# Two-layer conditioned trunk with retention heads and an MLP

A Trainium2 kernel in raw Bass, and a series of changes to it. Each change is traced through the code, then its result is given.

The kernel runs two layers over 512 tokens with a width of 1024, and each engine has its own instruction stream, ordered against the others only by semaphores. The sync engine streams weight units into the four slots of `w_raw` and modulation rows into the four slots of `ada_raw`, and it reuses a slot once `w_lo_done` or `ada_done` shows that the old contents were consumed. The scalar engine copies each weight unit into a high part, the vector or pool engine subtracts it to get a low part, and the tensor engine forms three products per block in PSUM. The vector engine also reduces the modulation rows pair by pair into `mod`, guarded by `ada_in`, `ada_done` and `mod_added`, and adds gated residuals into `x`. Waits name absolute counts, inside the loops computed from indices such as the layer, step and slot.

## The inputs

The reference program's inputs, by name, type and shape:

~~~text
x: float32 [1, 512, 1024]
c: float32 [1, 1024]
norm1_g: float32 [2, 1024]
w_in: float32 [2, 1024, 3584]
conv_w: float32 [2, 3, 512]
ret_norm_g: float32 [2, 512]
w_out: float32 [2, 1024, 1024]
norm2_g: float32 [2, 1024]
w_up: float32 [2, 1024, 4096]
w_down: float32 [2, 4096, 1024]
w_ada: float32 [2, 1024, 6144]
b_ada: float32 [2, 6144]
final_g: float32 [1024]
~~~

## The kernel

This version passes the check below. Parts that the changes do not touch are left out, as marked.

~~~python
from contextlib import ExitStack
import concourse.bass as bass
from concourse import mybir
P = 128
D = 1024
T = 512
DEPTH = 2
KT = D // P
HEADS = 4
EPS = 1e-6
SLOTS = 4
UNITS = 100
STEPS = UNITS // SLOTS
MODS = 6 * KT
TOKEN_TILES = T // P
HALVES = (slice(0, T // 2), slice(T // 2, T))
WHOLE = slice(0, T)
HALVES_D = (slice(0, D // 2), slice(D // 2, D))
SQ_MIX, SQ_MLP = 4 + 2 * 4, 2 * KT
SQ = SQ_MIX + SQ_MLP
FIRST_MODS = 2 * KT
CHUNK = 4
CHUNKS = 4 * KT // CHUNK
PAIRS = 13
EARLY, ADAS = 12, MODS
U_V, U_QK, U_HEAD, U_OUT = 0, 4, 12, 28
U_UP = 36
U_PLAIN, U_PAIR, U_LAST = 40, 48, 96
EA_QK, EA_HEAD, EA_UP, EA_PAIR = 0, 8, 16, 22
EA = EA_PAIR + 3 * PAIRS
ED_HEAD, ED_OUT, ED_DOWN = 0, 8, 20
ED_LAST = ED_DOWN + 7 * KT
ED = ED_LAST + 2 * KT
XS_H, XS_Y, XS_H2, XS_U = 0, 16, 24, 40
XS = 72
C_G1, C_G2, C_CONV, C_RET = 0, 8, 16, 28
PARAMS = 32
# ... lines 38 to 40 left out
ALU = mybir.AluOpType
ACT = mybir.ActivationFunctionType
AX_X = mybir.AxisListType.X
def trunk(nc, xT, c_cols, weights, ada, params, bias, final_g, identity, tables, outT):
    with ExitStack() as ctx:
        def sb(name, shape, dt=F32):
            return ctx.enter_context(nc.sbuf_tensor(name, shape, dt))
        def sem(name):
            return ctx.enter_context(nc.semaphore(name))
# ... lines 50 to 133 left out
        ps = ctx.enter_context(nc.psum_tensor("ps", [P, 8, T], F32))
        S_BANK = (4, 5, 6, 6)
        S_COL = (0, 0, 0, 256)
        S_AT = (0, 512, 896, 1152)
        STAT, RMS, O = 4, 5, 7
        OUT_BANK = ((6, 7, 0, 1), (2, 3, 6, 7))
        QK_BANK = (4, 5, 2, 3)
        LAST_BANK = ((0, 1, 2, 3, 6, 7, 0, 1), (2, 3, 6, 7, 2, 3, 6, 7))
# ... lines 142 to 188 left out
        conv_step = sem("conv_step")
        gate_step = sem("gate_step")
        rsq_ready = sem("rsq_ready")
        out_ready, out_done = sem("out_ready"), sem("out_done")
        block = ctx.enter_context(nc.Block())
        def below(value, limit, size=1):
            return nc.s_assert_within(value, 0, limit - size,
                                      skip_runtime_bounds_check_because="under If(l < DEPTH - 1) or If(h < HEADS - 1)")
        @block.sync
        def _(sp):
            def load_weight(l, step, j):
                u = l * UNITS + step * SLOTS + (SLOTS + j)
                sp.wait_ge(w_lo_done, u + 1)
                sp.dma_start(w_raw[:, j, :], weights[bass.ds(below(u, DEPTH * UNITS), 1), :, :].rearrange("a p n -> p (a n)")
                             ).then_inc(w_in[j], 16)
            def load_ada(b, slot, since):
                sp.wait_ge(ada_done, b + (SLOTS - since + 1))
                sp.dma_start(ada_raw[:, slot, :],
                             ada[bass.ds(below(b + FIRST_MODS, DEPTH * MODS), 1), :, :].rearrange("a p n -> p (a n)")
                             ).then_inc(ada_in[slot], 16)
            def load_step(l, step, adas, b, since=SLOTS):
                for j in range(SLOTS):
                    load_weight(l, step, j)
                    for a in range(j * adas // SLOTS, (j + 1) * adas // SLOTS):
                        load_ada(b + a, a % since, since)
            sp.dma_start(c_col[:, 0, :], c_cols).then_inc(c_in, 16)
            sp.dma_start(ident[:], identity).then_inc(c_in, 16)
            def load_x(i):
                sp.dma_start(x[:, 4 * i:4 * i + 4, :], xT[4 * i:4 * i + 4, :, :].rearrange("k p t -> p k t")
                             ).then_inc(x_in[i], 16)
            def load_shift(k):
                sp.dma_start(arena[:, 2 * k, :], ada[2 * k, :, :]).then_inc(sh_in[k], 16)
            def load_scale(k):
                sp.dma_start(arena[:, 2 * k + 1, :], ada[2 * k + 1, :, :]).then_inc(sc_in[k], 16)
            load_x(0)
            sp.dma_start(bia[:], bias).then_inc(par_in, 16)
            sp.dma_start(par[:], params).then_inc(par_in, 16)
            load_x(1)
            load_scale(0)
            load_shift(0)
            for j in range(SLOTS):
                sp.dma_start(w_raw[:, j, :], weights[j, :, :]).then_inc(w_in[j], 16)
                if j == 1:
                    load_scale(1)
            for k in range(1, KT):
                load_shift(k)
                if k + 1 < KT:
                    load_scale(k + 1)
            sp.dma_start(fin_g[:], final_g).then_inc(fin_in, 16)
            sp.wait_ge(w_lo_done, 2 * SLOTS)
            with sp.Fori(0, DEPTH) as l:
                b0 = l * MODS
                for j in range(SLOTS):
                    load_weight(l, 0, j)
                with sp.If(l < 1):
                    at = slice(HEADS * T, HEADS * T + 2 * T)
                    sp.dma_start(tab[:, at], tables[:, at]).then_inc(rope_in, 16)
                for j in range(SLOTS):
                    load_ada(b0 + j, j, SLOTS)
                at = slice(0, HEADS * T)
                sp.dma_start(tab[:, at], tables[:, at]).then_inc(decay_in, 16)
                load_step(l, 1, 4, b0 + 4)
                load_step(l, 2, 4, b0 + 8)
                with sp.Fori(0, HEADS) as i:
                    load_step(l, i + 3, 2, b0 + i * 2 + 12, since=2)
                for j in range(SLOTS):
                    load_weight(l, 7, j)
                    load_ada(b0 + (20 + j), j, 2 if j < 2 else SLOTS)
                for j in range(SLOTS):
                    load_ada(b0 + (24 + j), j, SLOTS)
                for j in range(SLOTS):
                    load_weight(l, 8, j)
                    if j < 2:
                        load_ada(b0 + (28 + j), j, SLOTS)
                for j in range(2):
                    load_ada(b0 + (30 + j), j, 2)
                load_step(l, 9, 0, 0)
                load_step(l, 10, 0, 0)
                with sp.Fori(0, 3) as i:
                    for q in range(4):
                        def rows():
                            with sp.If(l < DEPTH - 1):
                                for a in range(2):
                                    load_ada(b0 + i * 6 + (32 + 2 * q + a), a, 2)
                        load_step(l, i * 4 + (11 + q), 0, 0)
                        if q < 2:
                            rows()
                        if q == 2:
                            with sp.If(i < 2):
                                rows()
                load_step(l, 23, 0, 0)
                with sp.If(l < DEPTH - 1):
                    load_step(l, 24, 0, 0)
            for half, at in enumerate(HALVES):
                for k in range(0, KT, 2):
                    sp.wait_ge(out_ready, half * KT + k + 2)
                    sp.dma_start(outT[k:k + 2, :, at].rearrange("k p t -> p k t"), x[:, k:k + 2, at]
                                 ).then_inc(out_done, 16)
            sp.wait_ge(out_done, 16 * KT)
        @block.tensor
        def _(pe):
            def three(bank, j, k, hi, lo, first, last, at=WHOLE):
                out, hi, lo = ps[:, bank, at], hi[:, at], lo[:, at]
                wh, wl = w_hi[:, j, k * P:(k + 1) * P], w_lo[:, j, k * P:(k + 1) * P]
                nc.tensor.matmul(out, wh, hi, start=first, stop=False, skip_group_check=True)
                nc.tensor.matmul(out, wh, lo, start=False, stop=False, skip_group_check=True)
                return nc.tensor.matmul(out, wl, hi, start=False, stop=last, skip_group_check=True)
            def unit(u, j, bank, hi, lo, k0=0, first=True, last=True):
                pe.wait_ge(w_lo_done, u + (SLOTS + 1))
                for k in range(KT):
                    mm = three(bank, j, k, hi[:, k0 + k, :], lo[:, k0 + k, :], first and k == 0, last and k == KT - 1)
                mm.then_inc(pe_unit, 1)
            def unit_half(j, bank, half, hi, lo, k0=0, first=True, last=True):
                for k in range(KT):
                    mm = three(bank, j, k, hi[:, k0 + k, :], lo[:, k0 + k, :], first and k == 0, last and k == KT - 1,
                               HALVES[half])
                if half:
                    mm.then_inc(pe_unit, 1)
                elif last:
                    mm.then_inc(pe_half, 1)
            def mean_squares(n, half, added, tiles=2):
                pe.wait_ge(ssum_added, added + 2)
                for t in range(half * 2, half * 2 + tiles):
                    mm = nc.tensor.matmul(ps[:, STAT, t:t + 1], ssum[:, t * P:(t + 1) * P], mean_d[:],
                                          start=True, stop=True, skip_group_check=True)
                mm.then_inc(stat_ps, 1)
            def spread(n, half, at):
                pe.wait_ge(norm_r, n * 4 + half * 2)
                nc.tensor.matmul(ps[:, RMS, at], ones[:], ssum[:, at], start=True, stop=True).then_inc(rinv_ps, 1)
            def v_tile(k, t, units, start, last, own=False):
                a, b = units
                out = ps[:, t, a * P:b * P].rearrange("p (a n) -> p a n", n=P)
# ... lines 321 to 415 left out
            def pair(u, l, p, evac):
# ... lines 417 to 447 left out
                product(C12, s_hi[:, S4, :], s_lo[:, S4, :], lambda k: h_hi[:, 4 + k, HALVES[1]],
                        lambda k: h_lo[:, 4 + k, HALVES[1]]).then_inc(pe_unit, 2)
            pe.sem_inc(pe_unit, SLOTS)
            pe.sem_inc(o_ps, 1)
# ... lines 452 to 460 left out
            pe.wait_ge(mean_ready, 1)
            pe.wait_ge(w_lo_done, 2 * SLOTS)
            for k in range(KT):
                pe.wait_ge(xs_lo, 2 * k + 2)
                if k < KT - 1:
                    for t in range(TOKEN_TILES):
                        v_tile(k, t, (0, SLOTS), k == 0, False)
            v_end(KT - 1, range(TOKEN_TILES))
            with pe.Fori(0, DEPTH) as l:
                u0, ea, ed, xs = l * UNITS, l * EA, l * ED, l * XS
                for j in range(2 * SLOTS):
                    if j in (2, 3):
                        pe.wait_ge(v_centered, l * TOKEN_TILES + j)
                    elif j >= SLOTS:
                        pe.wait_ge(evac_act, ea + (EA_QK + j - SLOTS + 1))
                    unit(u0 + (U_QK + j), j % SLOTS, QK_BANK[j % SLOTS], h_hi, h_lo)
                with pe.Fori(0, HEADS) as h:
                    uh = u0 + h * SLOTS + U_HEAD
                    pe.wait_ge(evac_act, ea + h * 2 + (EA_HEAD - 1))
                    unit(uh, 0, 0, h_hi, h_lo)
                    pe.wait_ge(cur_ready, l * HEADS + h + 1)
                    pe.wait_ge(qk_split, l * HEADS + h + 1)
# ... lines 483 to 493 left out
                    nc.tensor.matmul(ps[:, S_BANK[3], S_COL[3]:S_COL[3] + P], k_last[:],
                                     qkT[:, bass.ds(h * 2, 1), 3 * P:T].rearrange("p a t -> p (a t)"),
                                     start=False, stop=True, skip_group_check=True).then_inc(s_ps, 1)
                    pe.wait_ge(evac_act, ea + h * 2 + EA_HEAD)
                    unit(uh + 1, 1, 1, h_hi, h_lo)
# ... lines 499 to 552 left out
                for half in range(2):
                    for j in range(SLOTS):
                        if half == 0:
                            pe.wait_ge(w_lo_done, u0 + (U_LAST + j + SLOTS + 1))
                        down_half(j, half, ed + (2 + ED_LAST))
                        if half and j == 0:
                            mean_squares(n, 0, added + KT)
                        if half and j == 1:
                            spread(n, 0, HALVES[0])
                with pe.If(l < DEPTH - 1):
                    v_step(u0 + UNITS, xs + XS, n, added + SQ_MLP)
            mean_squares(2 * DEPTH, 1, DEPTH * SQ)
            pe.wait_ge(out_ready, KT)
            spread(2 * DEPTH, 1, HALVES[1])
        @block.scalar
        def _(act):
            def split_hi(l, step, j, cols=slice(0, D)):
                u = l * UNITS + step * SLOTS + (SLOTS + j)
                act.wait_ge(w_in[j], (l * STEPS + step) * 16 + 32)
                act.wait_ge(pe_unit, u + 1)
                nc.scalar.copy(w_hi[:, j, cols], w_raw[:, j, cols]).then_inc(w_hi_done, 1)
            def pe_has(l, u):
                act.wait_ge(pe_unit, l * UNITS + u + (SLOTS + 1))
            def qk_high(l, h):
                act.wait_ge(rope_done, l * 8 + h * 2 + 4)
# ... lines 578 to 580 left out
            def norm_root(n, half, tiles=2):
                act.wait_ge(stat_ps, n * 2 + half)
                t = slice(half * 2, half * 2 + 2) if tiles == 2 else slice(0, tiles)
                nc.scalar.activation(std[:, t], ps[:, STAT, t], ACT.Sqrt, bias=eps[:, 0:1]).then_inc(norm_std, 1)
# ... lines 585 to 593 left out
            def between(l, step, n, which, squares):
                def tiles(*ks):
                    for k in ks:
                        high(n, which, 0, k)
                squares(0)
                norm_root(n, 0)
                if which:
                    split_hi(l, step, 0)
                    split_hi(l, step, 1)
                tiles(0, 1)
                squares(1)
                tiles(2, 3)
                squares(2)
                tiles(4)
                split_hi(l, step, 2)
                tiles(5, 6)
                squares(3)
                tiles(7)
                split_hi(l, step, 3)
                norm_root(n, 1)
                for k in range(KT):
                    high(n, which, 1, k)
# ... lines 616 to 633 left out
            def first_shift(k):
                act.wait_ge(sh_product, k)
                nc.scalar.activation(arena[:, 2 * k, :], arena[:, 2 * k, :], ACT.Identity,
                                     accum_out=sh_sum[:, k:k + 1]).then_inc(sh_summed, 1)
                act.wait_ge(sh_summed, k + 1)
                nc.scalar.activation(mod[:, 2 * k:2 * k + 1], sh_sum[:, k:k + 1], ACT.Identity,
                                     bias=bia[:, 2 * k:2 * k + 1]).then_inc(sh_ready, 1)
# ... lines 641 to 653 left out
            first_split(2)
            first_split(3)
            first_high(0)
            for k in range(1, KT):
                first_shift(k)
                first_high(k)
            with act.Fori(0, DEPTH) as l:
                for j in range(SLOTS):
                    if j < 2:
                        act.wait_ge(w_in[j], l * (STEPS * 16) + 32)
                        act.wait_ge(pe_unit, l * U_LAST + (SLOTS + j + 1))
                        nc.scalar.copy(w_hi[:, j, :], w_raw[:, j, :]).then_inc(w_hi_done, 1)
                    else:
                        split_hi(l, 0, j)
                with act.If(l > 0):
                    act.wait_ge(evac_dve, l * ED + 2)
                    for i in range(2):
                        nc.scalar.copy(ps[:, 6 + i, :], c_act[:, HALVES_D[i]]).then_inc(c_ready, 1)
                for i in range(2):
                    for j in range(SLOTS):
                        bank = QK_BANK[j]
# ... lines 675 to 677 left out
                        nc.scalar.copy(buf_b[64:128, j % 2, :], ps[0:64, bank, :])
                        nc.scalar.copy(buf_a[:, j % 2, :], ps[:, bank, :]).then_inc(evac_act, 1)
                        split_hi(l, i + 1, j)
                        if i == 1 and j == 1:
                            qk_high(l, 0)
                with act.Fori(0, HEADS) as h:
                    n = l * HEADS + h
                    pe_has(l, h * 4 + U_HEAD)
                    nc.scalar.activation(egr[:], ps[:, 0, :], ACT.Exp, scale=-1.0)
                    nc.scalar.copy(gr[:], ps[:, 0, :]).then_inc(evac_act, 1)
                    split_hi(l, h + 3, 0)
                    pe_has(l, h * 4 + (U_HEAD + 1))
                    nc.scalar.copy(cc, ps[:, 1, :]).then_inc(evac_act, 1)
                    split_hi(l, h + 3, 1)
                    act.wait_ge(rope_done, l * 8 + 10)
# ... lines 693 to 749 left out
                def pair_step(i, q):
                    p, step = i * 4 + q, i * 4 + (10 + q)
                    evac = i * 12 + (EA_PAIR + 3 * q)
                    tile = 2 * q + 6
                    def pair_has(count):
                        act.wait_ge(pair_ps, l * (6 * PAIRS) + i * 24 + (6 * q + count))
                    pair_has(1)
                    nc.scalar.copy(ps[:, C12, HALVES[0]], ps[:, C11, HALVES[0]]).then_inc(pair_copied, 1)
                    pair_has(2)
                    nc.scalar.copy(buf_a[:, 1, HALVES[0]], ps[:, M7, HALVES[0]]).then_inc(pair_copied, 1)
                    pair_has(3)
                    nc.scalar.copy(ps[:, C21, HALVES[0]], ps[:, C12, HALVES[0]]).then_inc(pair_copied, 1)
                    pair_has(4)
                    nc.scalar.activation(buf_a[:, 0, HALVES[0]], ps[:, C11, HALVES[0]], ACT.Relu).then_inc(evac_act, 1)
                    pair_has(5)
                    nc.scalar.copy(buf_a[:, 1, HALVES[1]], ps[:, C12, HALVES[0]]).then_inc(pair_copied, 1)
                    split_hi(l, step, 3)
                    def next_high(*which):
                        for at, index in which:
                            s_high(p + 1, at, index)
                    if q < 4:
                        next_high((S3, 1), (S1, 2), (S2, 3))
                    else:
                        with act.If(i < 2):
                            next_high((S3, 1), (S1, 2), (S2, 3))
                    pe_has(l, i * 16 + (U_PAIR + 4 * q - 3))
                    nc.scalar.activation(buf_a[:, 0, HALVES[1]], ps[:, C12, HALVES[0]], ACT.Relu
                                         ).then_inc(evac_act, 1)
                    split_hi(l, step + 1, 0)
                    u_square(tile, i * 8, evac + 2)
                    act.wait_ge(c2_added, l * (2 * PAIRS) + i * 8 + (2 * q + 6))
                    nc.scalar.activation(buf_a[:, 1, :], buf_a[:, 1, :], ACT.Relu).then_inc(evac_act, 1)
                    split_hi(l, step + 1, 1, slice(T, D) if q < 4 else slice(0, D))
                    u_high(tile, i * 8, tile % 8)
                    u_square(tile + 1, i * 8, evac + 3)
                    if q < 4:
                        next_high((S4, 4))
                    else:
                        with act.If(i < 2):
                            next_high((S4, 4))
                    u_high(tile + 1, i * 8, tile % 8 + 1)
                    split_hi(l, step + 1, 2)
                pair_step(0, 0)
                with act.Fori(0, 3) as i:
                    for q in range(1, 5):
                        pair_step(i, q)
                split_hi(l, 23, 3)
                with act.If(l < DEPTH - 1):
                    for j in range(2):
                        act.wait_ge(w_in[j], (l * STEPS + 24) * 16 + 32)
                        pe_has(l, U_LAST - 3)
                        nc.scalar.copy(v_hi[:, j, :], w_raw[:, j, :]).then_inc(w_hi_done, 1)
                added = l * SQ + SQ_MIX
                def down_square(half, m):
                    act.wait_ge(evac_dve, l * ED + (2 + ED_LAST + half * KT + m + 1))
                    square(added, half * KT + m, x[:, m, HALVES[half]], HALVES[half])
                def down_squares(j):
                    down_square(1, 2 * j)
                    down_square(1, 2 * j + 1)
                for m in range(KT):
                    down_square(0, m)
                with act.If(l < DEPTH - 1):
                    between(l, 24, l * 2 + 2, 0, down_squares)
                with act.If(l > DEPTH - 2):
                    down_squares(0)
                    norm_root(l * 2 + 2, 0)
                    for j in range(1, SLOTS):
                        down_squares(j)
                    norm_root(l * 2 + 2, 1)
        @block.vector
        def _(dve):
            def split_lo(l, step, j, cols=slice(0, D)):
                dve.wait_ge(w_hi_done, l * UNITS + step * SLOTS + (SLOTS + j + 1))
                nc.vector.tensor_tensor(w_lo[:, j, cols], w_raw[:, j, cols], w_hi[:, j, cols].bitcast(F32), ALU.subtract
                                        ).then_inc(w_lo_done, 1)
            def pe_has(l, u):
                dve.wait_ge(pe_unit, l * UNITS + u + (SLOTS + 1))
            def reduce_ada(use, slot, j, pair, by=c_act[:]):
                dve.wait_ge(ada_in[slot], use * 16 + 16)
                if j == 0:
                    dve.wait_ge(mod_added, pair + KT)
                nc.vector.tensor_tensor_reduce(out=ada_raw[:, slot, :], in0=ada_raw[:, slot, :], in1=by,
                                               scale=1.0, scalar=0.0, op0=ALU.mult, op1=ALU.add,
                                               accum_out=ada_sum[:, j:j + 1]).then_inc(ada_done, 1)
            def add_bias(pair, col):
                dve.wait_ge(ada_done, pair * 2 + (SLOTS + 2))
                nc.vector.tensor_tensor(mod[:, bass.ds(col, 2)], ada_sum[:],
                                        bia[:, bass.ds(below(pair * 2 + FIRST_MODS, DEPTH * MODS, 2), 2)],
                                        ALU.add).then_inc(mod_added, 1)
            def early_ada(l, b):
                pair = l * (MODS // 2) + b // 2
                reduce_ada(l * (5 if b % SLOTS >= 2 else 19) + b // SLOTS, b % SLOTS, b % 2, pair, c_row)
                if b % 2:
                    add_bias(pair, FIRST_MODS + b - 1)
            def ada_pair(l, p, col, j, later=False):
                if isinstance(p, int) and p in (11, 13):
                    reduce_ada(l * 5 + (p - 5) // 2, 2 + j, j, l * (MODS // 2) + p)
                elif isinstance(p, int) and p < 16:
                    reduce_ada(l * 19 + (p - 3 if p < 12 else p - 5 if p > 13 else 2 + p // 2), j, j, l * (MODS // 2) + p)
                else:
                    reduce_ada(l * 19 + p - (5 if later else 3), j, j, l * (MODS // 2) + p)
                if j:
                    add_bias(l * (MODS // 2) + p, col)
            def xs_low(l, i, out, full, hi):
                dve.wait_ge(xs_hi, l * XS + i + 1)
                nc.vector.tensor_tensor(out, full, hi.bitcast(F32), ALU.subtract).then_inc(xs_lo, 1)
            def norm_scale(n, half, tiles=2):
                t0 = half * 2 if tiles == 2 else 0
                dve.wait_ge(norm_std, n * 2 + half)
                nc.vector.reciprocal(rstd[:, t0:t0 + tiles], std[:, t0:t0 + tiles]).then_inc(norm_r, 1)
                dve.wait_ge(norm_r, n * 4 + (half * 2 - 1))
                nc.vector.tensor_tensor(ssum[:, t0 * P:(t0 + tiles) * P].rearrange("p (a b) -> p a b", b=P),
                                        ident[:].unsqueeze(1).to_broadcast([P, tiles, P]),
                                        rstd[:, t0:t0 + tiles].unsqueeze(2).to_broadcast([P, tiles, P]), ALU.mult
                                        ).then_inc(norm_r, 1)
            def norm_gain(n, which, scale, g):
                nc.vector.scalar_tensor_tensor(out=gm[:, which, :], in0=scale, scalar=1.0, in1=g,
                                               op0=ALU.add, op1=ALU.mult).then_inc(gm_ready, 1)
# ... lines 868 to 885 left out
            def between(l, step, xs, n, which, rest):
                def tiles(half, *ks):
                    for k in ks:
                        if k < KT:
                            product(xs, n, which, half, k)
                        if k:
                            low(xs, which, half, k - 1)
                rest(0)
                norm_scale(n, 0)
                if which:
                    split_lo(l, step, 0)
                tiles(0, 0, 1)
                rest(1)
                tiles(0, 2, 3, 4)
                rest(2)
                tiles(0, 5, 6)
                rest(3)
                tiles(0, 7, 8)
                dve.wait_ge(w_lo_done, l * UNITS + (step * SLOTS + 2 * SLOTS + 2))
                split_lo(l, step, 2)
                split_lo(l, step, 3)
                norm_scale(n, 1)
                tiles(1, *range(KT + 1))
# ... lines 909 to 921 left out
            def center_v(l, i, t):
                if t < 3:
                    dve.wait_ge(v_ready, l * 3 + (t + 1))
                else:
                    pe_has(l, U_V + 3)
                dve.wait_ge(v_centered, l * TOKEN_TILES + (i + 1))
                vp = ps[:, t, :].rearrange("p (h e) -> p h e", e=P)
                nc.vector.tensor_reduce(vsum[:], vp, AX_X, ALU.add).then_inc(v_summed, 1)
                dve.wait_ge(v_summed, l * TOKEN_TILES + (i + 1))
                nc.vector.scalar_tensor_tensor(
                    out=v_tok[:, :, t * P:(t + 1) * P], in0=vsum[:].unsqueeze(2).to_broadcast([P, HEADS, P]),
                    scalar=-1.0 / P, in1=vp, op0=ALU.mult, op1=ALU.add).then_inc(v_centered, 1)
            def residual(m, bank, gate_col, at=WHOLE):
                xm = x[:, bass.ds(m, 1), at].rearrange("p a t -> p (a t)")
                nc.vector.scalar_tensor_tensor(out=xm, in0=ps[:, bank, at], scalar=mod[:, bass.ds(m + gate_col, 1)],
                                               in1=xm, op0=ALU.mult, op1=ALU.add).then_inc(evac_dve, 1)
# ... lines 938 to 976 left out
            def first_gain(k):
                dve.wait_ge(sc_summed, k + 2)
                nc.vector.tensor_scalar(gm[:, 0, k:k + 1], sc_sum[:, k:k + 1], sc_bias[:, k:k + 1],
                                        par[:, C_G1 + k:C_G1 + k + 1], ALU.add, ALU.mult).then_inc(gm_ready, 1)
# ... lines 981 to 988 left out
            def first_low(k):
                dve.wait_ge(xs_hi, 2 * k + 2)
                nc.vector.scalar_tensor_tensor(out=h_lo[:, k, :], in0=xr, scalar=mod[:, 2 * k:2 * k + 1],
                                               in1=h_hi[:, k, :].bitcast(F32), op0=ALU.add, op1=ALU.subtract
                                               ).then_inc(xs_lo, 2)
            def first_split(j):
                dve.wait_ge(w_hi_done, j + 1)
                nc.vector.tensor_tensor(w_lo[:, j, :], w_raw[:, j, :], w_hi[:, j, :].bitcast(F32), ALU.subtract
                                        ).then_inc(w_lo_done, 1)
            first_scale(0)
            first_gain(0)
            dve.wait_ge(sh_in[0], 16)
            nc.vector.tensor_tensor_reduce(out=arena[:, 0, :], in0=arena[:, 0, :], in1=c_row,
                                           scale=1.0, scalar=0.0, op0=ALU.mult, op1=ALU.add,
                                           accum_out=sh_sum[:, 0:1]).then_inc(sh_summed, 1)
            dve.wait_ge(norm_std, 1)
            nc.vector.reciprocal(rstd[:], std[:]).then_inc(norm_r, 1)
            dve.wait_ge(sh_summed, 1)
            nc.vector.tensor_scalar(mod[:, 0:1], sh_sum[:, 0:1], bia[:, 0:1], None, ALU.add).then_inc(sh_ready, 1)
            first_scale(1)
# ... lines 1009 to 1012 left out
            for k in range(1, KT):
                first_product(k)
                if k + 1 < KT:
                    first_scale(k + 1)
                    first_gain(k + 1)
                first_low(k)
            with dve.Fori(0, DEPTH) as l:
                split_lo(l, 0, 0)
                split_lo(l, 0, 1)
                for i in range(2):
                    center_v(l, i, 2 + i)
                    split_lo(l, 0, 2 + i)
                center_v(l, 2, 0)
                center_v(l, 3, 1)
                dve.wait_ge(c_ready, l * 2 + 2)
# ... lines 1028 to 1086 left out
                           y_hi[:, bass.ds(h * 2, 1), :].rearrange("p a t -> p (a t)"))
                    xs_low(l, h * 2 + (XS_Y + 1), y_lo[:, bass.ds(h * 2 + 1, 1), :].rearrange("p a t -> p (a t)"),
                           buf_b[:, 1, :], y_hi[:, bass.ds(h * 2 + 1, 1), :].rearrange("p a t -> p (a t)"))
                    split_lo(l, h + 3, 3)
                for j in range(SLOTS):
                    ada_pair(l, 10 + j // 2, FIRST_MODS + 20 + j // 2 * 2, j % 2)
                dve.wait_ge(mod_added, l * 24 + 12)
                for j in range(SLOTS):
                    pe_has(l, U_OUT + j)
                    residual(j, j, M_GATE1)
                    split_lo(l, 7, j)
                    ada_pair(l, 12 + j // 2, M_GATE2 + j // 2 * 2, j % 2, later=True)
                def out_rest(j):
                    pe_has(l, U_OUT + SLOTS + j)
                    residual(SLOTS + j, OUT_BANK[1][j], M_GATE1, HALVES[1])
                for j in range(SLOTS):
                    dve.wait_ge(pe_half, l * 16 + j + 1)
                    residual(SLOTS + j, OUT_BANK[0][j], M_GATE1, HALVES[0])
                    if j < 2:
                        ada_pair(l, 14, M_GATE2 + 4, j, later=True)
                dve.wait_ge(mod_added, l * 24 + 20)
                norm_gain(l * 2 + 1, 1, mod[:, M_SC2:M_SC2 + KT], par[:, bass.ds(l * PARAMS + C_G2, KT)])
                between(l, 8, l * XS + XS_H2, l * 2 + 1, 1, out_rest)
                def u_low(tile, base, slot):
                    xs_low(l, base + (XS_U + tile), u_lo[:, slot, :], buf_b[:, tile % 2, :], u_hi[:, slot, :])
                sh_low, sh_high = mod[:, M_SH2:M_SH2 + 4], mod[:, M_SH2 + 4:M_SH2 + KT]
                def t_of(t, k):
                    return t_full[:, t, k, :]
                def t_first():
                    nc.vector.tensor_tensor(sh_step[:], sh_high, sh_low, ALU.subtract).then_inc(t_raw, 1)
                    dve.wait_ge(xr_ready, l * 32 + 24)
                    nc.vector.tensor_tensor(t_full[:, T1, :, :], xr_all[:, 0:4, HALVES[1]],
                                            xr_all[:, 0:4, HALVES[0]], ALU.subtract).then_inc(t_raw, 1)
                    dve.wait_ge(t_raw, l * 5 + 1)
                    for k in range(4):
# ... lines 1122 to 1125 left out
                def t_second():
                    for t, of, half, seen in ((T2, T1, 1, 2), (T4, T2, 0, 4)):
                        dve.wait_ge(t_raw, l * 5 + seen)
                        for k in range(4):
                            mm = nc.vector.scalar_tensor_tensor(out=t_of(t, k), in0=xr_all[:, 4 + k, HALVES[half]],
                                                                scalar=mod[:, M_SH2 + 4 + k:M_SH2 + 5 + k],
                                                                in1=t_of(of, k), op0=ALU.add, op1=ALU.subtract)
                        mm.then_inc(t_raw, 1)
# ... lines 1134 to 1145 left out
                def raw_loaded(step):
                    for j in range(2):
                        dve.wait_ge(w_in[j], (l * STEPS + step) * 16 + 32)
                def s_seen(p, count):
                    dve.wait_ge(s_raw, l * (4 * PAIRS) + p * 4 + count)
                def s3_sum():
                    s_sum(S3, block_of(0, 0), block_of(1, 0), ALU.subtract)
                def s1_sum():
                    s_sum(S1, block_of(1, 0), block_of(1, 1), ALU.add)
# ... lines 1155 to 1160 left out
                def residuals(u, group):
                    for m in range(4):
                        if m % 2 == 0:
                            pe_has(l, u + (2 + m // 2))
                        residual(4 * group + m, 4 + m, M_GATE2)
                def gate_pair(pair_at, col):
                    for j in range(2):
                        ada_pair(l, pair_at, col, j, later=True)
                t_first()
                split_lo(l, 9, 0)
                split_lo(l, 9, 1)
                u_low(0, 0, 0)
                u_low(1, 0, 1)
                split_lo(l, 9, 2)
                u_low(2, 0, 2)
                split_lo(l, 9, 3)
                u_low(3, 0, 3)
                t_second()
                u_low(4, 0, 4)
                raw_loaded(10)
                s3_sum()
                s1_sum()
                s2_sum(0)
                s4_sum(0)
                split_lo(l, 10, 0)
                t_low(T3, 1)
# ... lines 1187 to 1194 left out
                def pair_step(i, q):
                    p, step = i * 4 + q, i * 4 + (10 + q)
                    tile = 2 * q + 6
                    def pair_has(count):
                        dve.wait_ge(pair_ps, l * (6 * PAIRS) + i * 24 + (6 * q + count))
                    if q == 1:
                        dve.wait_ge(mod_added, l * 24 + 24)
                    residuals(i * 16 + (U_PAIR - 8 + 4 * q), q % 2)
                    split_lo(l, step, 3)
                    def next_rows():
                        with dve.If(l < DEPTH - 1):
                            gate_pair(i * 3 + (15 + q), i * 6 + 2 * q - 2)
                    if q == 0:
                        gate_pair(15, M_GATE2 + 6)
                    if q in (1, 2):
                        next_rows()
                    if q == 3:
                        with dve.If(i < 2):
                            next_rows()
                    def next_early():
# ... lines 1215 to 1252 left out
                            s_low(p + 1, S4, 4)
                    split_lo(l, step + 1, 2)
                pair_step(0, 0)
                with dve.Fori(0, 3) as i:
                    for q in range(1, 5):
                        pair_step(i, q)
                with dve.If(l < DEPTH - 1):
                    dve.wait_ge(mod_added, l * 24 + 32)
                    norm_gain(l * 2 + 2, 0, mod[:, 1:2 * KT:2],
                              par[:, bass.ds(below(l * PARAMS + PARAMS + C_G1, DEPTH * PARAMS, KT), KT)])
                residuals(U_LAST - 4, 1)
                split_lo(l, 23, 3)
                with dve.If(l < DEPTH - 1):
                    for j in range(2):
                        dve.wait_ge(w_hi_done, l * UNITS + (25 * SLOTS + j + 1))
                        nc.vector.tensor_tensor(v_lo[:, j, :], w_raw[:, j, :], v_hi[:, j, :].bitcast(F32), ALU.subtract
                                                ).then_inc(w_lo_done, 1)
                def down_rest(j):
                    for m in (2 * j, 2 * j + 1):
                        if m % 2:
                            pe_has(l, U_LAST + j)
                        else:
                            dve.wait_ge(pe_half, l * 16 + (SLOTS + KT + j + 1))
                        residual(m, LAST_BANK[1][m], M_GATE2, HALVES[1])
                for m in range(KT):
                    dve.wait_ge(pe_half, l * 16 + (SLOTS + m + 1))
                    residual(m, LAST_BANK[0][m], M_GATE2, HALVES[0])
                with dve.If(l < DEPTH - 1):
                    between(l, 24, l * XS + XS, l * 2 + 2, 0, down_rest)
                with dve.If(l > DEPTH - 2):
                    down_rest(0)
                    norm_scale(l * 2 + 2, 0)
                    down_rest(1)
                    final(0)
                    down_rest(2)
                    down_rest(3)
# ... lines 1289 to 1291 left out
        def _(pool):
            def clear_sum(n):
                pool.wait_ge(rinv_ps, n * 2 - 1)
                zero = z[:, 0:1].to_broadcast([P, T])
                nc.gpsimd.tensor_tensor(ssum[:], zero, zero, ALU.add).then_inc(ssum_clear, 1)
            def add_square(n, added, s, slot, at=WHOLE):
                pool.wait_ge(sq_ready, added + s + 1)
                pool.wait_ge(ssum_clear, n)
                pool.wait_ge(ssum_added, added + s + 2)
                nc.gpsimd.tensor_tensor(ssum[:, at], ssum[:, at], buf_a[:, slot, at], ALU.add).then_inc(ssum_added, 1)
            def split_lo(l, step, j):
                pool.wait_ge(w_hi_done, l * UNITS + step * SLOTS + (SLOTS + j + 1))
                nc.gpsimd.tensor_tensor(w_lo[:, j, :], w_raw[:, j, :], w_hi[:, j, :].bitcast(F32), ALU.subtract
                                        ).then_inc(w_lo_done, 1)
            pool.sem_inc(ssum_added, 2)
            pool.sem_inc(rope_done, 2)
            def first_split(j):
                pool.wait_ge(w_hi_done, j + 1)
                nc.gpsimd.tensor_tensor(w_lo[:, j, :], w_raw[:, j, :], w_hi[:, j, :].bitcast(F32), ALU.subtract
                                        ).then_inc(w_lo_done, 1)
            def first_shift(k):
                pool.wait_ge(sh_in[k], 16)
                nc.gpsimd.tensor_tensor(arena[:, 2 * k, :], arena[:, 2 * k, :], c_act[:], ALU.mult
                                        ).then_inc(sh_product, 1)
            first_split(0)
            first_split(1)
            first_split(3)
            pool.wait_ge(c_ready, 2)
            for k in range(1, KT):
                first_shift(k)
            pool.wait_ge(rope_in, 16)
            with pool.Fori(0, DEPTH) as l:
                def current(h, n, roped):
                    zero = z[:, 0:1].to_broadcast([P, T])
                    pool.wait_ge(rope_done, l * 8 + roped)
                    pool.wait_ge(o_ps, n + 1)
                    nc.gpsimd.tensor_tensor(k_last[:], qkT[:, bass.ds(h * 2 + 1, 1), 3 * P:T].rearrange("p a t -> p (a t)"),
                                            z[:, 0:1].to_broadcast([P, P]), ALU.add)
                    pool.wait_ge(v_centered, n + 2)
                    nc.gpsimd.tensor_tensor(v_cur[:], v_tok[:, bass.ds(h, 1), :].rearrange("p a t -> p (a t)"),
                                            zero, ALU.add).then_inc(cur_ready, 1)
                for j in range(2 * SLOTS):
                    a, b = buf_a[:, j % 2, :], buf_b[:, j % 2, :]
                    pool.wait_ge(evac_act, l * EA + (EA_QK + j + 1))
                    nc.gpsimd.tensor_tensor(a, a, cos, ALU.mult)
                    nc.gpsimd.tensor_tensor(b, b, sin, ALU.mult).then_inc(rope_step, 1)
                    pool.wait_ge(rope_step, l * 8 + (j + 1))
                    nc.gpsimd.tensor_tensor(qkT[:, j, :], a, b, ALU.add).then_inc(rope_done, 1)
                    if j == 5:
# ... lines 1341 to 1396 left out
def kernel(x, c, norm1_g, w_in, conv_w, ret_norm_g, w_out, norm2_g, w_up, w_down, w_ada, b_ada, final_g):
# ... lines 1398 to 1420 left out
    aps = {k: nc.dram_tensor(k, v.shape, mybir.dt.from_np(v.dtype), kind="ExternalInput").ap()
           for k, v in arrays.items()}
    outT = nc.dram_tensor("outT", (KT, P, T), F32, kind="ExternalOutput").ap()
# ... lines 1424 to 1427 left out
~~~

## The check

Each version is built for the chip and then run in the instruction-level simulator with its race detector on. The run must end, and the outputs must be finite and agree with the reference within bounds. A version can fail by a data race (a PSUM bank conflict among them), a semaphore race, a deadlock, NaN or inf, wrong values, a read of memory that it has not written, or a refusal by the build. The simulator fills memory that was never written with NaN and refuses most reads of bytes that still belong to an earlier tile.

## Change 1, to the kernel above

~~~diff
--- before.py
+++ after.py
@@ -1205,6 +1205,7 @@
                         with dve.If(l < DEPTH - 1):
                             gate_pair(i * 3 + (15 + q), i * 6 + 2 * q - 2)
                     if q == 0:
+                        gate_pair(14, M_GATE2 + 4)
                         gate_pair(15, M_GATE2 + 6)
                     if q in (1, 2):
                         next_rows()
~~~

The change adds a call `gate_pair(14, M_GATE2 + 4)` before `gate_pair(15, M_GATE2 + 6)` in the `q == 0` branch of the vector engine's `pair_step`. Two things are to be checked: whether `ada_raw` slots 0 and 1 hold unreduced rows of pair 14 when this call reads them, and whether `ada_done` and `mod_added` advance once per row and once per pair.

Before this stage the vector engine has run `ada_pair(l, 14, M_GATE2 + 4, j, later=True)` for `j` of 0 and 1, which reduces rows 28 and 29 in place in slots 0 and 1. Those reductions satisfy the waits of `load_ada(b0 + (30 + j), j, 2)`, 33 and 34 on `ada_done` in layer 0. The sync engine then refills both slots with pair 15's rows, so no unreduced row of pair 14 is left for the new call.

In layer 0 `add_bias` for pair 14 waits for `ada_done` at 14 * 2 + 6 = 34, and the first call has already passed that wait. The repeated `reduce_ada` calls write `ada_sum` again and push the semaphore past 34, but the repeated `add_bias` still asks for 34. It therefore reads `ada_sum` with nothing ordering it behind the two new writes. The Trainium skill's VectorE page says that the drain between Vector instructions does not make such a read safe.

Consuming pair 15's rows as pair 14's is a second fault, but not an earlier race. `raw_loaded(10)` has waited for weights that the sync engine loads after those rows, both loads span 128 partitions and so use all 16 DMA engines, and the Trainium skill's DMA page says that each engine's increment lands only after that engine's earlier writes. The race on `ada_sum` comes within the call itself.

Verdict: it fails with a data race.

Result: the version failed with a data race.

~~~text
RaceCondition: Single-core race (core 0)
READ(ada_sum) without proper synchronization with prior op WRITE(ada_sum) which is DVE instruction #346, but this READ is only synchronized with DVE instructions through #338.
Prior Instruction I-6502 : DVE TENSOR_TENSOR_REDUCE wait:S[mod_added]>=R[DVE_tmp_6203] out=[dt.float32@ada_raw_set:[[4096, 128], [1, 1024]], dt.float32@ada_sum_set:[[2, 128], [1, 1]]] in=[dt.float32@ada_raw_set:[[4096, 128], [1, 1024]], dt.float32@c_act_set:[[1024, 128], [1, 1024]], 0, 1] isa_opcode=174 verify=True op_name=TENSOR_TENSOR_REDUCE rd1_en=True subdim=0 shape=CustomDveShape.TTSS imm2=0.0 row=1 perf_max=0 stateful=False 
[cut]
~~~

## Change 2, to the kernel above

~~~diff
--- before.py
+++ after.py
@@ -256,14 +256,13 @@
                     load_ada(b0 + (20 + j), j, 2 if j < 2 else SLOTS)
                 for j in range(SLOTS):
                     load_ada(b0 + (24 + j), j, SLOTS)
-                for j in range(SLOTS):
-                    load_weight(l, 8, j)
-                    if j < 2:
-                        load_ada(b0 + (28 + j), j, SLOTS)
+                for j in range(2):
+                    load_ada(b0 + (28 + j), j, SLOTS)
+                load_step(l, 8, 0, 0)
+                load_step(l, 9, 0, 0)
+                load_step(l, 10, 0, 0)
                 for j in range(2):
                     load_ada(b0 + (30 + j), j, 2)
-                load_step(l, 9, 0, 0)
-                load_step(l, 10, 0, 0)
                 with sp.Fori(0, 3) as i:
                     for q in range(4):
                         def rows():
@@ -1090,20 +1089,19 @@
                     split_lo(l, h + 3, 3)
                 for j in range(SLOTS):
                     ada_pair(l, 10 + j // 2, FIRST_MODS + 20 + j // 2 * 2, j % 2)
+                for j in range(2):
+                    ada_pair(l, 12, M_GATE2, j, later=True)
                 dve.wait_ge(mod_added, l * 24 + 12)
                 for j in range(SLOTS):
                     pe_has(l, U_OUT + j)
                     residual(j, j, M_GATE1)
                     split_lo(l, 7, j)
-                    ada_pair(l, 12 + j // 2, M_GATE2 + j // 2 * 2, j % 2, later=True)
                 def out_rest(j):
                     pe_has(l, U_OUT + SLOTS + j)
                     residual(SLOTS + j, OUT_BANK[1][j], M_GATE1, HALVES[1])
                 for j in range(SLOTS):
                     dve.wait_ge(pe_half, l * 16 + j + 1)
                     residual(SLOTS + j, OUT_BANK[0][j], M_GATE1, HALVES[0])
-                    if j < 2:
-                        ada_pair(l, 14, M_GATE2 + 4, j, later=True)
                 dve.wait_ge(mod_added, l * 24 + 20)
                 norm_gain(l * 2 + 1, 1, mod[:, M_SC2:M_SC2 + KT], par[:, bass.ds(l * PARAMS + C_G2, KT)])
                 between(l, 8, l * XS + XS_H2, l * 2 + 1, 1, out_rest)
@@ -1167,15 +1165,19 @@
                     for j in range(2):
                         ada_pair(l, pair_at, col, j, later=True)
                 t_first()
+                ada_pair(l, 13, M_GATE2 + 2, 0, later=True)
                 split_lo(l, 9, 0)
+                ada_pair(l, 13, M_GATE2 + 2, 1, later=True)
                 split_lo(l, 9, 1)
                 u_low(0, 0, 0)
                 u_low(1, 0, 1)
                 split_lo(l, 9, 2)
                 u_low(2, 0, 2)
+                ada_pair(l, 14, M_GATE2 + 4, 0, later=True)
                 split_lo(l, 9, 3)
                 u_low(3, 0, 3)
                 t_second()
+                ada_pair(l, 14, M_GATE2 + 4, 1, later=True)
                 u_low(4, 0, 4)
                 raw_loaded(10)
                 s3_sum()
~~~

The change moves the reductions of ada pairs 12, 13 and 14 on the vector engine, and reorders the sync engine's `load_ada` calls against the weight loads of steps 8 to 10. Two things are to be checked: whether the waits on `ada_done`, `ada_in` and `w_lo_done` form no cycle in the new order, and whether each `M_GATE2` column of `mod` is written before `residual` reads it.

Counts are for layer 0. `add_bias` waits for `pair * 2 + (SLOTS + 2)`, so row b's reduction brings `ada_done` to b + 5. Rows 24 and 25 wait for 25 and 26, which pair 10 gives, and stand behind step 7's weight loads, as row 23 of pair 11 already does. Pair 12 can therefore follow pair 11 at once. Its reductions give 29 and 30, which rows 28 and 29 await, now ahead of step 8.

Loads of steps 8, 9 and 10 wait only for splits of steps 7, 8 and 9. Rows 26 to 29, which pairs 13 and 14 read, are all issued before step 8. Rows 30 and 31 wait for 33 and 34, which pair 14 gives before `raw_loaded(10)`, and they precede step 11. No wait depends on itself.

The add for pair p brings `mod_added` to p + 9. `residuals` in `pair_step(0, 0)` reads columns of pairs 12 and 13, and pair 14's first `reduce_ada` has by then waited for 22, pair 13's count. For columns of pairs 14 and 15, the `q == 1` branch waits for 24.

Verdict: it passes the check.

Result: the version passed the check.

## Change 3, to the kernel above

~~~diff
--- before.py
+++ after.py
@@ -838,7 +838,7 @@
                                         ALU.add).then_inc(mod_added, 1)
             def early_ada(l, b):
                 pair = l * (MODS // 2) + b // 2
-                reduce_ada(l * (5 if b % SLOTS >= 2 else 19) + b // SLOTS, b % SLOTS, b % 2, pair, c_row)
+                reduce_ada(l * (6 if b % SLOTS >= 2 else 18) + b // SLOTS, b % SLOTS, b % 2, pair, c_row)
                 if b % 2:
                     add_bias(pair, FIRST_MODS + b - 1)
             def ada_pair(l, p, col, j, later=False):
~~~

The change alters the per-layer multipliers in `early_ada` that set the awaited `ada_in` count, from 5 to 6 for slots 2 and 3 and from 19 to 18 for slots 0 and 1. Two things are to be checked: whether layer 1's waits on slots 0 and 1 imply that the row read has landed, and whether those on slots 2 and 3 name counts reachable at that point.

Layer 0 loads these rows into slot 0: 0, 4 and 8, then 12, 14, 16 and 18, then 20, 24, 28 and 30, and eight more through `rows()`, which runs for q 0 and 1 in three trips and for q 2 in two. That is 19 loads of 16 increments, so `ada_in[0]` ends the layer at 304, and layer 1's first row raises it to 320.

`early_ada(1, 0)` now calls `reduce_ada` with a use of 18, and its wait is 18 * 16 + 16 = 304. The last row that layer 0 loads into slot 0 already met that count. The reduction reads `ada_raw[:, 0, :]` while the load of layer 1's row 0 is not awaited, which is a race.

Slots 2 and 3 take five rows a layer: 2, 6, 10, 22 and 26 in slot 2. Layer 1's row 2 brings `ada_in[2]` to 96, but the new wait is 112, row 6's count. Row 6's load waits for `ada_done` at 55, which includes row 2's reduction, so these two would block each other. The race comes first, because the vector engine reaches row 0's reduction before row 2's wait.

Verdict: it fails with a data race.

Result: the version failed with a data race.

~~~text
RaceCondition: Single-core race (core 0)
READ(ada_raw) without proper synchronization with prior op WRITE(ada_raw) that updates ada_in0 to 320, but this READ only waited on ada_in0 >= 304. The prior op is SDMA packets on HWDGE queue of SP (qSPDynamicHW) engines 0,1,2,3,4,5,6,7,8,9,10,11,12,13,14,15 (#181 on engine 0).
Prior Instruction I-163 :  SP DMACopy out=[dt.float32@ada_raw_set:[[4096, 128], [1, 1024]], R64[SP_bcreg0_lo:SP_bcreg0_hi]] in=[dt.float32@ada_set:R[SP_tmp_161][[1024, 128], [1, 1024]], R64[SP_bcreg0_lo:SP_bcreg0_hi]] queue=qSPDynamicHW mode=Copy oob_is_err=True cce_op=AluOpType.bypass single_packet=False ant_dge_precooked=True  update:S[ada_in0]+=16
[cut]
~~~
